# A change to a kernel

A Trainium2 kernel in Tile. Each change is traced through the code before it is run; then its result is given, and at the end why.

## The reference

~~~python
import numpy as np
def setup_inputs():
    batch, heads, seq, dim = (8, 12, 1024, 64)
    return {'Q': np.random.randn(batch, heads, seq, dim).astype(np.float32), 'K': np.random.randn(batch, heads, seq, dim).astype(np.float32), 'V': np.random.randn(batch, heads, seq, dim).astype(np.float32), 'stride': 64}
def reference(Q: np.ndarray, K: np.ndarray, V: np.ndarray, stride: int) -> np.ndarray:
    batch, heads, seq, dim = Q.shape
    scale = 1.0 / np.sqrt(dim)
    result = np.zeros_like(V)
    for i in range(seq):
        attend_positions = np.arange(0, seq, stride)
        q = Q[:, :, i:i + 1, :].copy()
        k = K[:, :, attend_positions, :].copy()
        v = V[:, :, attend_positions, :].copy()
        scores = np.einsum('bhqd,bhkd->bhqk', q, k) * scale
        weights = np.exp(scores - np.max(scores, axis=-1, keepdims=True))
        weights = weights / (np.sum(weights, axis=-1, keepdims=True) + 1e-10)
        result[:, :, i, :] = np.einsum('bhqk,bhkd->bhqd', weights, v)[:, :, 0, :]
    return result.astype(np.float32)
import numpy as _np_drawn
_drawn = setup_inputs
def setup_inputs():
    _np_drawn.random.seed(228257001)
    return _drawn()
~~~

## The kernel

This version passes the check below.

~~~python
import dataclasses
import math
from contextlib import ExitStack
import concourse.bass as bass
import concourse.tile as tile
from concourse import bass_utils, mybir
from concourse._compat import with_exitstack
FP32 = mybir.dt.float32
BF16 = mybir.dt.bfloat16
I16 = mybir.dt.int16
I32 = mybir.dt.int32
AF = mybir.ActivationFunctionType
ALU = mybir.AluOpType
def _ap_with(ap: bass.AP, new_ap, extra_offset: int = 0) -> bass.AP:
    return dataclasses.replace(
        ap, ap=[list(p) for p in new_ap], offset=ap.offset + extra_offset
    )
def _copy(nc, out: bass.AP, in_: bass.AP):
    sides = [
        mybir.BassSymbolicTensorAccessPattern(
            ap=side.ap, dtype=side.dtype, bass_ap=side,
            is_dma=True, for_custom_bir_dma=True,
        )
        for side in (in_, out)
    ]
    return nc.sync.add_instruction(
        mybir.InstDMACopy(
            name=nc.get_next_instruction_name(), engine=mybir.EngineType.SP,
            ins=sides[:1], outs=sides[1:], queue="qSPDynamicHW",
            mode="Copy",
        )
    )
class Program:
    ENGINES = ("PE", "DVE", "ACT", "POOL", "SP")
    def __init__(self, nc, tc):
        self.nc, self.tc, self.ops = nc, tc, []
        self.writer, self.readers = {}, {}
    def op(self, engine, fn, reads=(), writes=(), after=(), lane=None):
        i = len(self.ops)
        deps, own = set(after), set()
        for k in reads:
            deps.add(self.writer.get(k))
            own.add(self.writer.get(k))
        for k in writes:
            deps.update(self.readers.get(k, ()))
            deps.add(self.writer.get(k))
            own.add(self.writer.get(k))
        deps.discard(None)
        for k in reads:
            self.readers.setdefault(k, []).append(i)
        for k in writes:
            self.writer[k], self.readers[k] = i, []
        self.ops.append(dict(engine=engine, fn=fn, lane=lane or engine, deps=deps, own=own))
        return i
    def plan(self):
        known = {e: {} for e in self.ENGINES}
        before = {e: {} for e in self.ENGINES}
        signals = set()
        for i, o in enumerate(self.ops):
            e, waits = o["engine"], []
            for d in sorted(o["deps"], reverse=True):
                p = self.ops[d]
                if p["lane"] == e and (e == "PE" or d not in o["own"]):
                    continue
                if known[e].get(p["lane"], -1) >= d:
                    continue
                waits.append(d)
                for k, v in p["done"].items():
                    known[e][k] = max(known[e].get(k, -1), v)
            o["waits"] = waits
            signals.update(waits)
            done = dict(known[e])
            if o["lane"] == e:
                for k, v in before[e].items():
                    done[k] = max(done.get(k, -1), v)
                before[e] = done
            done[o["lane"]] = i
            o["done"] = done
        counts = {}
        for i, o in enumerate(self.ops):
            transfer = o["lane"] != o["engine"]
            o["step"] = 16 if transfer else int(i in signals)
            if o["step"]:
                counts[o["lane"]] = counts.get(o["lane"], 0) + o["step"]
            o["count"] = counts.get(o["lane"], 0)
        return counts
    def emit(self):
        nc = self.nc
        engines = {
            "PE": nc.tensor, "DVE": nc.vector, "ACT": nc.scalar,
            "POOL": nc.gpsimd, "SP": nc.sync,
        }
        counts = self.plan()
        sems = {lane: self.tc.alloc_semaphore(f"at_{lane}") for lane in counts}
        with self.tc.tile_critical(no_gpsimd_drain=True):
            for o in self.ops:
                for d in o["waits"]:
                    p = self.ops[d]
                    engines[o["engine"]].wait_ge(sems[p["lane"]], p["count"])
                r = o["fn"]()
                if o["step"]:
                    r.then_inc(sems[o["lane"]], o["step"])
            for lane, n in counts.items():
                if lane.startswith("out"):
                    nc.sync.wait_ge(sems[lane], n)
@with_exitstack
def kernel_body(
    ctx: ExitStack,
    tc: tile.TileContext,
    Q: bass.AP,
    K: bass.AP,
    V: bass.AP,
    stride: int,
    out: bass.AP,
):
    nc = tc.nc
    B, H, S, D = Q.shape
    NK = S // stride
    scale = 1.0 / math.sqrt(D)
    P = 128
    HG = 4
    NG = B * H // HG
    NC = NG // 2
    SD = S * D
    KW = P + NK
    assert B * H == NG * HG and S == 1024 and D == 64 and NK == 16
    QBUFS = 10
    OBUFS = 8
    sb = ctx.enter_context(tc.tile_pool(name="sb", bufs=1))
    ps = ctx.enter_context(tc.tile_pool(name="ps", bufs=1, space=bass.MemoryType.PSUM))
    k_raw = sb.tile([P, NC, D], FP32, name="k_raw")
    v_raw = sb.tile([P, NC, D], FP32, name="v_raw")
    qn = [sb.tile([P, 32 * D], FP32, name=f"qn{i}") for i in range(QBUFS)]
    out_sb = [sb.tile([P, 4, 8, D], FP32, name=f"out_sb{i}") for i in range(OBUFS)]
    qb = [sb.tile([P, 32 * D], BF16, name=f"qb{i}") for i in range(2)]
    qt = [sb.tile([P, 32 * D], BF16, name=f"qt{i}") for i in range(2)]
    rec = [sb.tile([P, 8, 4], FP32, name=f"rec{i}") for i in range(2)]
    w_all = sb.tile([P, 3, 8, P], BF16, name="w_all")
    v_all = sb.tile([P, 3, 4 * D + 4], BF16, name="v_all")
    w_bufs, v_bufs = [w_all[:, i] for i in range(3)], [v_all[:, i] for i in range(3)]
    k_t = sb.tile([P, NG, 2, KW], BF16, name="k_t")
    k_bf = sb.tile([P, NC, D], BF16, name="k_bf")
    k_r = sb.tile([P, NC, D], BF16, name="k_r")
    v_bf = sb.tile([P, NC, D], BF16, name="v_bf")
    v_rep = sb.tile([P, NC, 2, D], BF16, name="v_rep")
    identity = sb.tile([P, P], BF16, name="identity")
    perm_v = sb.tile([P, 2, 2, 2, 2, NK], BF16, name="perm_v")
    ahead4 = sb.tile([P, 4], I16, name="ahead4")
    slot4 = sb.tile([P, 4], I16, name="slot4")
    s_sel = sb.tile([P, 4], BF16, name="s_sel")
    mask = sb.tile([P, 4, D], BF16, name="mask")
    sc_ps = [ps.tile([P, 512], FP32, name=f"sc{i}") for i in range(2)]
    o_ps = [ps.tile([P, 3, 512], FP32, name=f"o{i}") for i in range(2)]
    prog = Program(nc, tc)
    op = prog.op
    sc_turn, o_turn, stored = [0], [0], {}
    def load(g):
        n = P if g < 2 else 32
        op("SP", lambda: _copy(
            nc, qn[g % QBUFS],
            _ap_with(Q, [[HG * SD // n, n], [1, HG * SD // n]], g * HG * SD),
        ), writes=[f"qn{g % QBUFS}"], lane=f"q{g % QBUFS}")
    kv_src = [[stride * D, P], [2 * HG * SD, NC], [1, D]]
    def load_rows(name, tile_, src):
        op("SP", lambda: nc.sync.dma_start(tile_, _ap_with(src, kv_src)),
           writes=[name], lane=name)
    load_rows("k_raw", k_raw, K)
    load(0)
    load_rows("v_raw", v_raw, V)
    for g in range(1, QBUFS):
        load(g)
    op("POOL", lambda: nc.gpsimd.iota(ahead4, pattern=[[-16, 4]], base=64, channel_multiplier=1),
       writes=["ahead4"])
    op("POOL", lambda: nc.gpsimd.memset(identity, 0.0), writes=["identity"])
    op("POOL", lambda: nc.gpsimd.affine_select(
        out=identity, in_=identity, compare_op=ALU.not_equal, fill=1.0, base=0,
        pattern=[[-1, P]], channel_multiplier=1,
    ), reads=["identity"], writes=["identity"])
    id_v = identity.rearrange("p (c b a k) -> p c b a k", c=2, b=2, a=2)
    for c in range(2):
        for a in range(2):
            op("POOL", lambda c=c, a=a: nc.gpsimd.tensor_copy(
                out=perm_v[:, c, a],
                in_=id_v[:, c, :, a].unsqueeze(2).to_broadcast([P, 2, 2, NK]),
            ), reads=["identity"], writes=[f"perm{c}{a}"])
    op("DVE", lambda: nc.vector.memset(k_t[:, 0:8], 0.0),
       writes=[f"k_t0{c}{s}" for c in range(2) for s in range(4)])
    op("DVE", lambda: nc.vector.memset(w_all, 0.0),
       writes=[f"w{i}{a}" for i in range(3) for a in range(2)])
    op("POOL", lambda: nc.gpsimd.memset(k_t[:, 8:NG], 0.0),
       writes=[f"k_t{m}{c}{s}" for m in (1, 2) for c in range(2) for s in range(4)])
    op("DVE", lambda: nc.vector.tensor_single_scalar(
        out=slot4, in_=ahead4, scalar=48, op=ALU.bitwise_and
    ), reads=["ahead4"], writes=["slot4"])
    op("DVE", lambda: nc.vector.tensor_single_scalar(
        out=s_sel, in_=slot4, scalar=0, op=ALU.is_equal
    ), reads=["slot4"], writes=["s_sel"])
    op("DVE", lambda: nc.vector.tensor_copy(
        out=v_all[:, :, 4 * D :], in_=s_sel.unsqueeze(1).to_broadcast([P, 3, 4])
    ), reads=["s_sel"], writes=["vs"])
    op("DVE", lambda: nc.vector.tensor_copy(
        out=mask, in_=s_sel.unsqueeze(2).to_broadcast([P, 4, D])
    ), reads=["s_sel"], writes=["mask"])
    def key_rows(m):
        part = slice(4 * m, 4 * m + 4)
        op("ACT", lambda: nc.scalar.copy(k_bf[:, part], k_raw[:, part]),
           reads=["k_raw"], writes=[f"k_bf{m}"])
        op("DVE", lambda: nc.vector.transpose(
            k_r[:, part].rearrange("p n d -> p (n d)").bitcast(I32),
            k_bf[:, part].rearrange("p n d -> p (n d)").bitcast(I32),
        ), reads=[f"k_bf{m}"], writes=[f"k_r{m}"])
    def keys(m, c):
        for s in range(4):
            src, dst, col = 32 * (2 * c + s % 2), 32 * (2 * (s % 2) + s // 2), NK + 32 * s
            e, fn = ("DVE", nc.vector.tensor_copy) if m == 0 and s >= 2 else ("ACT", nc.scalar.copy)
            op(e, lambda fn=fn, s=s, src=src, dst=dst, col=col: fn(
                k_t[dst : dst + 32, 8 * m + c : 8 * m + 8 : 2, :, col : col + NK],
                k_r[src : src + 32, 4 * m : 4 * m + 4].rearrange(
                    "p n (a k f) -> p a n f k", a=2, f=2
                )[:, s // 2],
            ), reads=[f"k_r{m}"], writes=[f"k_t{m}{c}{s}"])
    def sc_buf():
        sc_turn[0] += 1
        return sc_turn[0] % 2
    def value_rows(n):
        for c in range(2):
            b = sc_buf()
            vp = sc_ps[b][:, 0 : NC // 2 * D].rearrange("p (n d) -> p n d", d=D)
            op("PE", lambda vp=vp, c=c: nc.tensor.matmul(
                vp, lhsT=perm_v[:, c].rearrange("p a b e k -> p (a b e k)"),
                rhs=v_bf[:, 6 * n : 6 * n + 6], start=True, stop=True,
            ), reads=["v_bf"] + [f"perm{c}{a}" for a in range(2)],
               writes=[f"sc{b}0", f"sc{b}1"])
            op("DVE", lambda vp=vp, c=c: nc.vector.tensor_copy(
                out=v_rep[:, 6 * n : 6 * n + 6, c], in_=vp
            ), reads=[f"sc{b}0", f"sc{b}1"], writes=[f"v_rep{n}{c}"])
    def values(g):
        v = v_bufs[g % 3]
        op("POOL", lambda: nc.gpsimd.tensor_tensor(
            out=v[:, 0 : 4 * D].rearrange("p (s d) -> p s d", s=4), in0=mask,
            in1=v_rep[:, g // 2, g % 2].unsqueeze(1).to_broadcast([P, 4, D]),
            op=ALU.mult,
        ), reads=["mask", f"v_rep{g // 12}{g % 2}"], writes=[f"v{g % 3}"],
           after=[stored[g - OBUFS]] if g >= OBUFS else [])
    half = 16 * D
    def cast(g):
        q, b = qn[g % QBUFS], qb[g % 2]
        if g >= 4:
            e, fn = ("POOL", nc.gpsimd.tensor_copy) if g % 2 else ("ACT", nc.scalar.copy)
            op(e, lambda: fn(b, q), reads=[f"qn{g % QBUFS}"], writes=[f"qb{g % 2}0", f"qb{g % 2}1"])
            return
        op("POOL", lambda: nc.gpsimd.tensor_copy(out=b[:, 0:half], in_=q[:, 0:half]),
           reads=[f"qn{g % QBUFS}"], writes=[f"qb{g % 2}0"])
        op("ACT", lambda: nc.scalar.copy(b[:, half:], q[:, half:]),
           reads=[f"qn{g % QBUFS}"], writes=[f"qb{g % 2}1"])
    def transpose(g):
        op("DVE", lambda: nc.vector.transpose(qt[g % 2].bitcast(I32), qb[g % 2].bitcast(I32)),
           reads=[f"qb{g % 2}0", f"qb{g % 2}1"], writes=[f"qt{g % 2}"])
    def scores(g):
        s = sc_buf()
        sc, q, w = sc_ps[s], qt[g % 2], w_bufs[g % 3]
        for e in range(2):
            for f in range(2):
                op("PE", lambda e=e, f=f: nc.tensor.matmul(
                    sc, lhsT=k_t[:, g, f, NK * (1 - e) : NK * (1 - e) + P],
                    rhs=_ap_with(
                        q, [q.ap[0], [D, 8], [16 * D, 2], [2, 32]],
                        extra_offset=8 * D * e + f,
                    ),
                    start=e + f == 0, stop=e + f == 2,
                ), reads=[f"qt{g % 2}"] + [f"k_t{g // 8}{g % 2}{i}" for i in range(4)],
                   writes=[f"sc{s}0", f"sc{s}1"])
        for a in range(2):
            wa = w[64 * a : 64 * a + 64]
            op("ACT", lambda a=a, wa=wa: nc.scalar.activation(
                out=_ap_with(wa, [wa.ap[0], [P, 8], [1, 2], [2, 32]], extra_offset=64 * a),
                in_=sc[64 * a : 64 * a + 64].rearrange("p (t x q) -> p t x q", t=8, x=2),
                func=AF.Exp, bias=0.0, scale=scale,
            ), reads=[f"sc{s}{a}"], writes=[f"w{g % 3}{a}"])
    def outputs(g, c):
        i0, n = ((0, 3), (3, 2), (5, 3))[c]
        t = o_turn[0] % 2
        o_turn[0] += 1
        o_buf, o_key, to_key = o_ps[t], f"o{t}", f"out{g % OBUFS}{c}"
        w, v, slot = w_bufs[g % 3], v_bufs[g % 3], out_sb[g % OBUFS]
        for i in range(n):
            op("PE", lambda i=i: nc.tensor.matmul(
                o_buf[:, i, 0 : 4 * D + 4], lhsT=w[:, i0 + i], rhs=v, start=True, stop=True,
            ), reads=[f"w{g % 3}0", f"w{g % 3}1", f"v{g % 3}", "vs"], writes=[o_key])
        r = rec[g % 2][:, i0 : i0 + n]
        o = o_buf[:, 0:n, 0 : 4 * D].rearrange("p i (s d) -> p i s d", s=4)
        to = slot[:, :, i0 : i0 + n].rearrange("p s i d -> p i s d")
        by = r.unsqueeze(3).to_broadcast([P, n, 4, D])
        r_key = f"rec{g % 2}{c}"
        sums = op("DVE", lambda: nc.vector.reciprocal(r, o_buf[:, 0:n, 4 * D : 4 * D + 4]),
                  reads=[o_key], writes=[r_key])
        if c < 2:
            op("DVE", lambda: nc.vector.tensor_tensor(out=to, in0=o, in1=by, op=ALU.mult),
               reads=[o_key, r_key], writes=[to_key])
        else:
            op("ACT", lambda: nc.scalar.copy(to, o), reads=[o_key], writes=[to_key], after=[sums])
            op("POOL", lambda: nc.gpsimd.tensor_tensor(out=to, in0=to, in1=by, op=ALU.mult),
               reads=[to_key, r_key], writes=[to_key])
    def store(g):
        o = out_sb[g % OBUFS]
        stored[g] = op("SP", lambda: _copy(
            nc,
            _ap_with(out, [[16 * D, P], [2 * SD, 2], [1, 16 * D]], g * HG * SD),
            _ap_with(o, [o.ap[0], [1, 1], [1, 32 * D]]),
        ), reads=[f"out{g % OBUFS}{c}" for c in range(3)], lane=f"out{g % OBUFS}")
    key_rows(0)
    keys(0, 0)
    cast(0)
    transpose(0)
    keys(0, 1)
    scores(0)
    cast(1)
    op("DVE", lambda: nc.vector.tensor_copy(out=v_bf, in_=v_raw), reads=["v_raw"], writes=["v_bf"])
    value_rows(0)
    values(0)
    values(1)
    transpose(1)
    cast(2)
    def ahead(g):
        if g + 2 < NG:
            transpose(g + 2)
        if g + 1 < NG:
            scores(g + 1)
        if g + 2 < NG:
            values(g + 2)
        if g + 3 < NG:
            cast(g + 3)
    for g in range(NG):
        if g > 0:
            ahead(g)
        for c in range(3):
            outputs(g, c)
        if g == 0:
            ahead(g)
        if g in (1, 5):
            key_rows(g // 4 + 1)
        if g in (2, 3, 6, 7):
            keys(g // 4 + 1, g % 4 - 2)
        if g == 4:
            value_rows(1)
        store(g)
        if g + QBUFS < NG:
            load(g + QBUFS)
    prog.emit()
_INS = ['Q', 'K', 'V', 'stride']
_OUTS = [((8, 12, 1024, 64), 'float32')]
_NUMBERS = {'stride': 64}
def kernel(**inputs):
    import numpy as _np
    import concourse.bacc as _bacc
    import concourse.tile as _tile
    from concourse import mybir as _mybir
    from concourse.bass_utils import run_bass_kernel_spmd as _run
    nc = _bacc.Bacc("TRN2", target_bir_lowering=False, num_devices=1)
    arrays, args = {}, []
    for name in _INS:
        if name in _NUMBERS:
            args.append(_NUMBERS[name])
            continue
        a = _np.ascontiguousarray(inputs[name])
        if a.dtype.kind in "iu":
            a = a.astype(_np.int64)
        arrays[f"in_{name}_dram"] = a
        args.append(nc.dram_tensor(f"in_{name}_dram", a.shape, _mybir.dt.from_np(a.dtype), kind="ExternalInput").ap())
    for i, (shape, dtype) in enumerate(_OUTS):
        dt = _mybir.dt.from_np(_np.dtype(dtype))
        args.append(nc.dram_tensor(f"out_{i}_dram", shape, dt, kind="ExternalOutput").ap())
    with _tile.TileContext(nc) as tc:
        kernel_body(tc, *args)
    r = _run(nc, [arrays], core_ids=[0])
    got = tuple(r.results[0][f"out_{i}_dram"] for i in range(len(_OUTS)))
    return got[0]
~~~

## The check

Each version is built for the chip and then run in the instruction-level simulator with its race detector on. The run must end, and the outputs must be finite and agree with the reference within bounds. A version can fail by a data race, a semaphore race, a deadlock, NaN or inf, wrong values, a read of memory that it has not written, or a refusal by the build. The simulator fills memory that was never written with NaN and refuses most reads of bytes that still belong to an earlier tile. Tile gives a tile its slot at its first write; tiles of one tag take their slots in the order in which the code first writes them, while other ready work may be reordered; a deadlock over slots is found when the kernel is built.

## Change 1, to the kernel above

~~~diff
--- before.py
+++ after.py
@@ -35,7 +35,7 @@
     def __init__(self, nc, tc):
         self.nc, self.tc, self.ops = nc, tc, []
         self.writer, self.readers = {}, {}
-    def op(self, engine, fn, reads=(), writes=(), after=(), lane=None):
+    def op(self, engine, fn, reads=(), writes=(), after=(), lane=None, gate=None, gates=()):
         i = len(self.ops)
         deps, own = set(after), set()
         for k in reads:
@@ -50,23 +50,40 @@
             self.readers.setdefault(k, []).append(i)
         for k in writes:
             self.writer[k], self.readers[k] = i, []
-        self.ops.append(dict(engine=engine, fn=fn, lane=lane or engine, deps=deps, own=own))
+        self.ops.append(dict(
+            engine=engine, fn=fn, lane=lane or engine, deps=deps, own=own,
+            gate=gate, gates=gates,
+        ))
         return i
     def plan(self):
         known = {e: {} for e in self.ENGINES}
         before = {e: {} for e in self.ENGINES}
         signals = set()
+        carriers = {}
+        for i, o in enumerate(self.ops):
+            if o["gate"]:
+                carriers.setdefault(o["gate"], []).append(i)
+        def learn(e, d):
+            for k, v in self.ops[d]["done"].items():
+                known[e][k] = max(known[e].get(k, -1), v)
         for i, o in enumerate(self.ops):
             e, waits = o["engine"], []
+            if e == "PE":
+                for gate, n in o["gates"]:
+                    assert carriers[gate][n - 1] < i, (i, gate, n)
+                    learn(e, carriers[gate][n - 1])
             for d in sorted(o["deps"], reverse=True):
                 p = self.ops[d]
                 if p["lane"] == e and (e == "PE" or d not in o["own"]):
                     continue
                 if known[e].get(p["lane"], -1) >= d:
                     continue
+                assert e != "PE", ("PE needs more gates", i, d, p["lane"])
+                while self.ops[d]["gate"]:
+                    assert any(self.ops[j]["lane"] == p["lane"] for j in range(d + 1, i)), (i, o, d, p)
+                    d = next(j for j in range(d + 1, i) if self.ops[j]["lane"] == p["lane"])
                 waits.append(d)
-                for k, v in p["done"].items():
-                    known[e][k] = max(known[e].get(k, -1), v)
+                learn(e, d)
             o["waits"] = waits
             signals.update(waits)
             done = dict(known[e])
@@ -79,30 +96,39 @@
         counts = {}
         for i, o in enumerate(self.ops):
             transfer = o["lane"] != o["engine"]
-            o["step"] = 16 if transfer else int(i in signals)
+            o["step"] = 16 if transfer else int(i in signals or o["engine"] == "PE")
+            if o["gate"]:
+                assert not transfer and i not in signals
+                o["step"] = 0
             if o["step"]:
                 counts[o["lane"]] = counts.get(o["lane"], 0) + o["step"]
             o["count"] = counts.get(o["lane"], 0)
-        return counts
-    def emit(self):
+        return counts, list(carriers)
+    def emit(self, pe):
         nc = self.nc
         engines = {
             "PE": nc.tensor, "DVE": nc.vector, "ACT": nc.scalar,
             "POOL": nc.gpsimd, "SP": nc.sync,
         }
-        counts = self.plan()
+        counts, names = self.plan()
         sems = {lane: self.tc.alloc_semaphore(f"at_{lane}") for lane in counts}
+        gates = {name: self.tc.alloc_semaphore(f"gate_{name}") for name in names}
         with self.tc.tile_critical(no_gpsimd_drain=True):
             for o in self.ops:
+                if o["engine"] == "PE":
+                    continue
                 for d in o["waits"]:
                     p = self.ops[d]
                     engines[o["engine"]].wait_ge(sems[p["lane"]], p["count"])
                 r = o["fn"]()
-                if o["step"]:
+                if o["gate"]:
+                    r.then_inc(gates[o["gate"]], 1)
+                elif o["step"]:
                     r.then_inc(sems[o["lane"]], o["step"])
             for lane, n in counts.items():
                 if lane.startswith("out"):
                     nc.sync.wait_ge(sems[lane], n)
+            pe(sems["PE"], gates)
 @with_exitstack
 def kernel_body(
     ctx: ExitStack,
@@ -123,43 +149,44 @@
     NC = NG // 2
     SD = S * D
     KW = P + NK
-    assert B * H == NG * HG and S == 1024 and D == 64 and NK == 16
+    TURN = 4
+    assert B * H == NG * HG and S == 1024 and D == 64 and NK == 16 and NG % TURN == 0
     QBUFS = 10
     OBUFS = 8
     sb = ctx.enter_context(tc.tile_pool(name="sb", bufs=1))
     ps = ctx.enter_context(tc.tile_pool(name="ps", bufs=1, space=bass.MemoryType.PSUM))
+    edge = sb.tile([P, 32], FP32, name="edge")
     k_raw = sb.tile([P, NC, D], FP32, name="k_raw")
     v_raw = sb.tile([P, NC, D], FP32, name="v_raw")
+    k_bf = sb.tile([P, NC, D], BF16, name="k_bf")
+    identity = sb.tile([P, P], BF16, name="identity")
     qn = [sb.tile([P, 32 * D], FP32, name=f"qn{i}") for i in range(QBUFS)]
+    qb = [sb.tile([P, 32 * D], BF16, name=f"qb{i}") for i in range(2)]
     out_sb = [sb.tile([P, 4, 8, D], FP32, name=f"out_sb{i}") for i in range(OBUFS)]
-    qb = [sb.tile([P, 32 * D], BF16, name=f"qb{i}") for i in range(2)]
     qt = [sb.tile([P, 32 * D], BF16, name=f"qt{i}") for i in range(2)]
     rec = [sb.tile([P, 8, 4], FP32, name=f"rec{i}") for i in range(2)]
-    w_all = sb.tile([P, 3, 8, P], BF16, name="w_all")
-    v_all = sb.tile([P, 3, 4 * D + 4], BF16, name="v_all")
-    w_bufs, v_bufs = [w_all[:, i] for i in range(3)], [v_all[:, i] for i in range(3)]
-    k_t = sb.tile([P, NG, 2, KW], BF16, name="k_t")
-    k_bf = sb.tile([P, NC, D], BF16, name="k_bf")
+    w_all = sb.tile([P, 2, 8, P], BF16, name="w_all")
+    v_all = sb.tile([P, 4, 4 * D + 4], BF16, name="v_all")
+    w_bufs, v_bufs = [w_all[:, i] for i in range(2)], [v_all[:, i] for i in range(4)]
+    k_t = sb.tile([P, NG + 1, 2, KW], BF16, name="k_t")
     k_r = sb.tile([P, NC, D], BF16, name="k_r")
     v_bf = sb.tile([P, NC, D], BF16, name="v_bf")
     v_rep = sb.tile([P, NC, 2, D], BF16, name="v_rep")
-    identity = sb.tile([P, P], BF16, name="identity")
     perm_v = sb.tile([P, 2, 2, 2, 2, NK], BF16, name="perm_v")
-    ahead4 = sb.tile([P, 4], I16, name="ahead4")
-    slot4 = sb.tile([P, 4], I16, name="slot4")
     s_sel = sb.tile([P, 4], BF16, name="s_sel")
     mask = sb.tile([P, 4, D], BF16, name="mask")
     sc_ps = [ps.tile([P, 512], FP32, name=f"sc{i}") for i in range(2)]
     o_ps = [ps.tile([P, 3, 512], FP32, name=f"o{i}") for i in range(2)]
     prog = Program(nc, tc)
     op = prog.op
-    sc_turn, o_turn, stored = [0], [0], {}
+    stored = {}
+    blocks = ((0, 3), (3, 2), (5, 3))
     def load(g):
         n = P if g < 2 else 32
         op("SP", lambda: _copy(
             nc, qn[g % QBUFS],
             _ap_with(Q, [[HG * SD // n, n], [1, HG * SD // n]], g * HG * SD),
-        ), writes=[f"qn{g % QBUFS}"], lane=f"q{g % QBUFS}")
+        ), writes=[f"qn{g % QBUFS}{h}" for h in range(2)], lane=f"q{g % QBUFS}")
     kv_src = [[stride * D, P], [2 * HG * SD, NC], [1, D]]
     def load_rows(name, tile_, src):
         op("SP", lambda: nc.sync.dma_start(tile_, _ap_with(src, kv_src)),
@@ -169,8 +196,6 @@
     load_rows("v_raw", v_raw, V)
     for g in range(1, QBUFS):
         load(g)
-    op("POOL", lambda: nc.gpsimd.iota(ahead4, pattern=[[-16, 4]], base=64, channel_multiplier=1),
-       writes=["ahead4"])
     op("POOL", lambda: nc.gpsimd.memset(identity, 0.0), writes=["identity"])
     op("POOL", lambda: nc.gpsimd.affine_select(
         out=identity, in_=identity, compare_op=ALU.not_equal, fill=1.0, base=0,
@@ -183,110 +208,101 @@
                 out=perm_v[:, c, a],
                 in_=id_v[:, c, :, a].unsqueeze(2).to_broadcast([P, 2, 2, NK]),
             ), reads=["identity"], writes=[f"perm{c}{a}"])
-    op("DVE", lambda: nc.vector.memset(k_t[:, 0:8], 0.0),
-       writes=[f"k_t0{c}{s}" for c in range(2) for s in range(4)])
+    op("DVE", lambda: nc.vector.memset(k_t, 0.0),
+       writes=[f"k_t{m}{c}{s}" for m in range(2) for c in range(2) for s in range(4)],
+       gate="scaled")
     op("DVE", lambda: nc.vector.memset(w_all, 0.0),
-       writes=[f"w{i}{a}" for i in range(3) for a in range(2)])
-    op("POOL", lambda: nc.gpsimd.memset(k_t[:, 8:NG], 0.0),
-       writes=[f"k_t{m}{c}{s}" for m in (1, 2) for c in range(2) for s in range(4)])
-    op("DVE", lambda: nc.vector.tensor_single_scalar(
-        out=slot4, in_=ahead4, scalar=48, op=ALU.bitwise_and
-    ), reads=["ahead4"], writes=["slot4"])
-    op("DVE", lambda: nc.vector.tensor_single_scalar(
-        out=s_sel, in_=slot4, scalar=0, op=ALU.is_equal
-    ), reads=["slot4"], writes=["s_sel"])
-    op("DVE", lambda: nc.vector.tensor_copy(
-        out=v_all[:, :, 4 * D :], in_=s_sel.unsqueeze(1).to_broadcast([P, 3, 4])
-    ), reads=["s_sel"], writes=["vs"])
-    op("DVE", lambda: nc.vector.tensor_copy(
+       writes=[f"w{i}{a}" for i in range(2) for a in range(2)], gate="scaled")
+    op("DVE", lambda: nc.vector.tensor_reduce(
+        out=s_sel, in_=identity.rearrange("p (h s k) -> p s h k", h=2, s=4),
+        op=ALU.max, axis=mybir.AxisListType.XY,
+    ), reads=["identity"], writes=["s_sel"])
+    op("POOL", lambda: nc.gpsimd.tensor_copy(
+        out=v_all[:, :, 4 * D :], in_=s_sel.unsqueeze(1).to_broadcast([P, 4, 4])
+    ), reads=["s_sel"], writes=["ones"])
+    op("POOL", lambda: nc.gpsimd.tensor_copy(
         out=mask, in_=s_sel.unsqueeze(2).to_broadcast([P, 4, D])
     ), reads=["s_sel"], writes=["mask"])
+    halves = (slice(0, 4), slice(4, NC))
     def key_rows(m):
-        part = slice(4 * m, 4 * m + 4)
+        part = halves[m]
         op("ACT", lambda: nc.scalar.copy(k_bf[:, part], k_raw[:, part]),
            reads=["k_raw"], writes=[f"k_bf{m}"])
         op("DVE", lambda: nc.vector.transpose(
             k_r[:, part].rearrange("p n d -> p (n d)").bitcast(I32),
             k_bf[:, part].rearrange("p n d -> p (n d)").bitcast(I32),
         ), reads=[f"k_bf{m}"], writes=[f"k_r{m}"])
-    def keys(m, c):
-        for s in range(4):
-            src, dst, col = 32 * (2 * c + s % 2), 32 * (2 * (s % 2) + s // 2), NK + 32 * s
-            e, fn = ("DVE", nc.vector.tensor_copy) if m == 0 and s >= 2 else ("ACT", nc.scalar.copy)
-            op(e, lambda fn=fn, s=s, src=src, dst=dst, col=col: fn(
-                k_t[dst : dst + 32, 8 * m + c : 8 * m + 8 : 2, :, col : col + NK],
-                k_r[src : src + 32, 4 * m : 4 * m + 4].rearrange(
-                    "p n (a k f) -> p a n f k", a=2, f=2
-                )[:, s // 2],
-            ), reads=[f"k_r{m}"], writes=[f"k_t{m}{c}{s}"])
-    def sc_buf():
-        sc_turn[0] += 1
-        return sc_turn[0] % 2
+    def keys(m, c, s):
+        part = halves[m]
+        src, dst, col = 32 * (2 * c + s % 2), 32 * (2 * (s % 2) + s // 2), NK + 32 * s
+        e, fn = ("POOL", nc.gpsimd.tensor_copy) if m == 0 and s >= 2 else ("ACT", nc.scalar.copy)
+        op(e, lambda: fn(
+            k_t[dst : dst + 32, 2 * part.start + c : 2 * part.stop : 2, :, col : col + NK],
+            k_r[src : src + 32, part].rearrange(
+                "p n (a k f) -> p a n f k", a=2, f=2
+            )[:, s // 2],
+        ), reads=[f"k_r{m}"] + ["mask", "turn"] * (e == "POOL"),
+           writes=[f"k_t{m}{c}{s}"] + ["turn"] * (e == "POOL"), gate="copied" if (m, c, s) == (0, 1, 1) else None)
+    def value_sums(n):
+        rows = o_ps[n][:, 0:2, 0 : NC // 2 * D].rearrange("p c (n d) -> p c n d", d=D)
+        for c in range(2):
+            r = nc.tensor.matmul(
+                rows[:, c], lhsT=perm_v[:, c].rearrange("p a b e k -> p (a b e k)"),
+                rhs=v_bf[:, 6 * n : 6 * n + 6], start=True, stop=True,
+            )
+        return r
     def value_rows(n):
-        for c in range(2):
-            b = sc_buf()
-            vp = sc_ps[b][:, 0 : NC // 2 * D].rearrange("p (n d) -> p n d", d=D)
-            op("PE", lambda vp=vp, c=c: nc.tensor.matmul(
-                vp, lhsT=perm_v[:, c].rearrange("p a b e k -> p (a b e k)"),
-                rhs=v_bf[:, 6 * n : 6 * n + 6], start=True, stop=True,
-            ), reads=["v_bf"] + [f"perm{c}{a}" for a in range(2)],
-               writes=[f"sc{b}0", f"sc{b}1"])
-            op("DVE", lambda vp=vp, c=c: nc.vector.tensor_copy(
-                out=v_rep[:, 6 * n : 6 * n + 6, c], in_=vp
-            ), reads=[f"sc{b}0", f"sc{b}1"], writes=[f"v_rep{n}{c}"])
+        op("PE", None, reads=["v_bf"] + [f"perm{c}{a}" for c in range(2) for a in range(2)],
+           writes=[f"o{n}"], gates=[("value", 1)])
+        rows = o_ps[n][:, 0:2, 0 : NC // 2 * D].rearrange("p c (n d) -> p c n d", d=D)
+        op("DVE", lambda: nc.vector.tensor_copy(
+            out=v_rep[:, 6 * n : 6 * n + 6].rearrange("p n c d -> p c n d"), in_=rows
+        ), reads=[f"o{n}"], writes=[f"v_rep{n}"])
     def values(g):
-        v = v_bufs[g % 3]
+        v = v_bufs[g % 4]
         op("POOL", lambda: nc.gpsimd.tensor_tensor(
             out=v[:, 0 : 4 * D].rearrange("p (s d) -> p s d", s=4), in0=mask,
             in1=v_rep[:, g // 2, g % 2].unsqueeze(1).to_broadcast([P, 4, D]),
             op=ALU.mult,
-        ), reads=["mask", f"v_rep{g // 12}{g % 2}"], writes=[f"v{g % 3}"],
-           after=[stored[g - OBUFS]] if g >= OBUFS else [])
+        ), reads=["mask", "v_rep0", "v_rep1"], writes=[f"v{g % 4}"], gate="masked")
     half = 16 * D
     def cast(g):
         q, b = qn[g % QBUFS], qb[g % 2]
-        if g >= 4:
-            e, fn = ("POOL", nc.gpsimd.tensor_copy) if g % 2 else ("ACT", nc.scalar.copy)
-            op(e, lambda: fn(b, q), reads=[f"qn{g % QBUFS}"], writes=[f"qb{g % 2}0", f"qb{g % 2}1"])
+        op("ACT", lambda: nc.scalar.copy(b[:, half:], q[:, half:]),
+           reads=[f"qn{g % QBUFS}1"], writes=[f"qb{g % 2}1"])
+        op("POOL", lambda: nc.gpsimd.tensor_copy(out=b[:, 0:half], in_=q[:, 0:half]),
+           reads=[f"qn{g % QBUFS}0"] + [f"qb{g % 2}1"] * (g >= 3) + ["turn"] * (g < 2), writes=[f"qb{g % 2}0"])
+    def transpose(g):
+        k_in = {0: "00", 1: "01", 8: "10", 9: "11"}.get(g)
+        op("DVE", lambda: nc.vector.transpose(qt[g % 2].bitcast(I32), qb[g % 2].bitcast(I32)),
+           reads=[f"qb{g % 2}0", f"qb{g % 2}1"] + [f"k_t{k_in}{s}" for s in range(4) if k_in],
+           writes=[f"qt{g % 2}"], gate="turned")
+    def scores(g):
+        s = g % 2
+        op("PE", None,
+           reads=[f"qt{g % 2}"] + [f"k_t{int(min(g, NG - 1) >= 8)}{g % 2}{i}" for i in range(4)],
+           writes=[f"sc{s}0", f"sc{s}1"], gates=[("turned", g + 1)])
+        if g == NG:
             return
-        op("POOL", lambda: nc.gpsimd.tensor_copy(out=b[:, 0:half], in_=q[:, 0:half]),
-           reads=[f"qn{g % QBUFS}"], writes=[f"qb{g % 2}0"])
-        op("ACT", lambda: nc.scalar.copy(b[:, half:], q[:, half:]),
-           reads=[f"qn{g % QBUFS}"], writes=[f"qb{g % 2}1"])
-    def transpose(g):
-        op("DVE", lambda: nc.vector.transpose(qt[g % 2].bitcast(I32), qb[g % 2].bitcast(I32)),
-           reads=[f"qb{g % 2}0", f"qb{g % 2}1"], writes=[f"qt{g % 2}"])
-    def scores(g):
-        s = sc_buf()
-        sc, q, w = sc_ps[s], qt[g % 2], w_bufs[g % 3]
-        for e in range(2):
-            for f in range(2):
-                op("PE", lambda e=e, f=f: nc.tensor.matmul(
-                    sc, lhsT=k_t[:, g, f, NK * (1 - e) : NK * (1 - e) + P],
-                    rhs=_ap_with(
-                        q, [q.ap[0], [D, 8], [16 * D, 2], [2, 32]],
-                        extra_offset=8 * D * e + f,
-                    ),
-                    start=e + f == 0, stop=e + f == 2,
-                ), reads=[f"qt{g % 2}"] + [f"k_t{g // 8}{g % 2}{i}" for i in range(4)],
-                   writes=[f"sc{s}0", f"sc{s}1"])
+        sc, w = sc_ps[s], w_bufs[g % 2]
         for a in range(2):
             wa = w[64 * a : 64 * a + 64]
             op("ACT", lambda a=a, wa=wa: nc.scalar.activation(
                 out=_ap_with(wa, [wa.ap[0], [P, 8], [1, 2], [2, 32]], extra_offset=64 * a),
                 in_=sc[64 * a : 64 * a + 64].rearrange("p (t x q) -> p t x q", t=8, x=2),
                 func=AF.Exp, bias=0.0, scale=scale,
-            ), reads=[f"sc{s}{a}"], writes=[f"w{g % 3}{a}"])
+            ), reads=[f"sc{s}{a}"], writes=[f"w{g % 2}{a}"], gate="raised" if a else None,
+               after=[stored[g - OBUFS]] if a and g >= OBUFS else [])
     def outputs(g, c):
-        i0, n = ((0, 3), (3, 2), (5, 3))[c]
-        t = o_turn[0] % 2
-        o_turn[0] += 1
+        t = (3 * g + c) % 2
         o_buf, o_key, to_key = o_ps[t], f"o{t}", f"out{g % OBUFS}{c}"
-        w, v, slot = w_bufs[g % 3], v_bufs[g % 3], out_sb[g % OBUFS]
-        for i in range(n):
-            op("PE", lambda i=i: nc.tensor.matmul(
-                o_buf[:, i, 0 : 4 * D + 4], lhsT=w[:, i0 + i], rhs=v, start=True, stop=True,
-            ), reads=[f"w{g % 3}0", f"w{g % 3}1", f"v{g % 3}", "vs"], writes=[o_key])
+        i0, n = blocks[c]
+        op("PE", None, reads=[f"w{g % 2}0", f"w{g % 2}1", f"v{g % 4}", "ones"], writes=[o_key],
+           gates=[
+               [("raised", g + 1), ("masked", g + 1), ("scaled", 2 * g + 2)],
+               [("copied", g + 1)], [("scaled", 2 * g + 3)],
+           ][c])
+        slot = out_sb[g % OBUFS]
         r = rec[g % 2][:, i0 : i0 + n]
         o = o_buf[:, 0:n, 0 : 4 * D].rearrange("p i (s d) -> p i s d", s=4)
         to = slot[:, :, i0 : i0 + n].rearrange("p s i d -> p i s d")
@@ -296,9 +312,10 @@
                   reads=[o_key], writes=[r_key])
         if c < 2:
             op("DVE", lambda: nc.vector.tensor_tensor(out=to, in0=o, in1=by, op=ALU.mult),
-               reads=[o_key, r_key], writes=[to_key])
+               reads=[o_key, r_key], writes=[to_key], gate="scaled")
         else:
-            op("ACT", lambda: nc.scalar.copy(to, o), reads=[o_key], writes=[to_key], after=[sums])
+            op("ACT", lambda: nc.scalar.copy(to, o), reads=[o_key], writes=[to_key, f"copy{g}"],
+               after=[sums])
             op("POOL", lambda: nc.gpsimd.tensor_tensor(out=to, in0=to, in1=by, op=ALU.mult),
                reads=[to_key, r_key], writes=[to_key])
     def store(g):
@@ -309,44 +326,84 @@
             _ap_with(o, [o.ap[0], [1, 1], [1, 32 * D]]),
         ), reads=[f"out{g % OBUFS}{c}" for c in range(3)], lane=f"out{g % OBUFS}")
     key_rows(0)
-    keys(0, 0)
+    for s in range(4):
+        keys(0, 0, s)
     cast(0)
     transpose(0)
-    keys(0, 1)
+    for s in range(4):
+        keys(0, 1, s)
     scores(0)
     cast(1)
-    op("DVE", lambda: nc.vector.tensor_copy(out=v_bf, in_=v_raw), reads=["v_raw"], writes=["v_bf"])
+    op("POOL", lambda: nc.gpsimd.tensor_copy(out=v_bf, in_=v_raw), reads=["v_raw"],
+       writes=["v_bf"], gate="value")
     value_rows(0)
+    transpose(1)
+    value_rows(1)
     values(0)
     values(1)
-    transpose(1)
     cast(2)
-    def ahead(g):
+    for g in range(NG):
         if g + 2 < NG:
             transpose(g + 2)
-        if g + 1 < NG:
-            scores(g + 1)
+        if g + 3 < NG:
+            cast(g + 3)
         if g + 2 < NG:
             values(g + 2)
-        if g + 3 < NG:
-            cast(g + 3)
-    for g in range(NG):
-        if g > 0:
-            ahead(g)
+        scores(g + 1)
         for c in range(3):
             outputs(g, c)
-        if g == 0:
-            ahead(g)
-        if g in (1, 5):
-            key_rows(g // 4 + 1)
-        if g in (2, 3, 6, 7):
-            keys(g // 4 + 1, g % 4 - 2)
-        if g == 4:
-            value_rows(1)
+        if g == 1:
+            key_rows(1)
+        if 2 <= g < 6:
+            for i in range(2 * g - 4, 2 * g - 2):
+                keys(1, i // 4, i % 4)
+        op("ACT", lambda: nc.scalar.nop(), reads=[f"copy{g}"], gate="copied")
+        if g == NG - 2:
+            op("DVE", lambda: nc.vector.nop(), gate="turned")
         store(g)
         if g + QBUFS < NG:
             load(g + QBUFS)
-    prog.emit()
+    def pe_stream(done, gates):
+        pe = nc.tensor
+        def score_products(g, k):
+            for e in range(2):
+                for f in range(2):
+                    r = pe.matmul(
+                        sc_ps[g % 2], lhsT=k_t[:, k, f, NK * (1 - e) : NK * (1 - e) + P],
+                        rhs=_ap_with(
+                            qt[g % 2], [qt[g % 2].ap[0], [D, 8], [16 * D, 2], [2, 32]],
+                            extra_offset=8 * D * e + f,
+                        ),
+                        start=e + f == 0, stop=e + f == 2,
+                    )
+            r.then_inc(done, 1)
+        pe.wait_ge(gates["turned"], 1)
+        score_products(0, 0)
+        pe.wait_ge(gates["value"], 1)
+        for n in range(2):
+            value_sums(n).then_inc(done, 1)
+        with pe.Fori(0, NG // TURN) as turn:
+            for j in range(TURN):
+                pe.wait_ge(gates["turned"], j + 2)
+                score_products(j + 1, turn * TURN + (j + 1))
+                for c, (i0, n) in enumerate(blocks):
+                    if c == 0:
+                        pe.wait_ge(gates["raised"], j + 1)
+                        pe.wait_ge(gates["masked"], j + 1)
+                    if c == 1:
+                        pe.wait_ge(gates["copied"], j + 1)
+                    else:
+                        pe.wait_ge(gates["scaled"], 2 * j + 2 + c // 2)
+                    for i in range(n):
+                        r = pe.matmul(
+                            o_ps[(3 * j + c) % 2][:, i, 0 : 4 * D + 4],
+                            lhsT=w_bufs[j % 2][:, i0 + i], rhs=v_bufs[j % 4],
+                            start=True, stop=True,
+                        )
+                    r.then_inc(done, 1)
+            for name, n in (("turned", 1), ("raised", 1), ("masked", 1), ("scaled", 2), ("copied", 1)):
+                pe.sem_inc(gates[name], -n * TURN)
+    prog.emit(pe_stream)
 _INS = ['Q', 'K', 'V', 'stride']
 _OUTS = [((8, 12, 1024, 64), 'float32')]
 _NUMBERS = {'stride': 64}
~~~

### Trace

**1. Hunks in order.**
- `Program`: ops may carry a `gate` semaphore instead of their lane count. PE ops only learn from `gates`, under the assert "PE needs more gates". PE is emitted by `pe(...)`.
- Tiles: unused `edge`, `w_all` 2 slots, `v_all` 4 slots, `k_t` NG+1 rows.
- `load`: keys `qn..0/1`.
- Setup: one `k_t` memset and the `w_all` memset on gate `scaled`; `s_sel` from `tensor_reduce`; `mask` and ones on POOL.
- `keys`: two halves; for m=0, s>=2 the engine goes from DVE to POOL.
- `value_rows`: PSUM `o_ps[n]`, banks 0:2.
- `transpose`, `scores`, `outputs`: gates `turned`, `raised`, `masked`, `scaled`, `copied`.
- Main loop: new order, an ACT nop and a DVE nop as carriers.
- `pe_stream`: `Fori` of 6 turns, 4 groups each, `sem_inc` by negative amounts.

**2. `s_sel`.** The old value: (p+64−16s)&48==0, so s == (p//16)%4. The new value: column = h·64+s·16+k, max over h,k of the identity row, which is 1 at s=(p%64)//16. They match. `ALU.max` accumulates nothing in bf16. `identity` is written by POOL and read under its key.

**3. `value_sums`.** Each c writes 384 fp32 into its own bank with start and stop. The DVE copy maps "p n c d -> p c n d" onto `rows`, as the old `v_rep[:, 6n:6n+6, c]` did. `v_bf` is now a POOL cast from SBUF to SBUF, which is legal.

**4. PE done count.** The plan order is scores(0), value 0, value 1, then scores(g+1) and three outputs per g. The stream issues the same order, one `then_inc(done, 1)` per planned op. scores(24) reads `k_t[:, 24]`, zeroed by the memset, and `qt[0]`. Its gate is ("turned", 25): 24 transposes plus the DVE nop. That nop is traced at g=22, before scores(24) at g=23, so the carrier assert holds.

**5. Gate numbers against the loop.** For g=4t+j, each turn subtracts 4 (8 for `scaled`).
- `turned`: j+2+4t = g+2, as planned for scores(g+1).
- `raised`, `masked`, `copied`: g+1.
- `scaled`, c=0: 2g+2. With two memsets first, carrier 2g+2 is the multiply of (g−1, c=1). Outputs(g,0) uses buffer g%2; (g−1,1) used (3g−2)%2 = g%2. Correct.
- c=2: 2g+3 is the multiply of (g,0), same buffer.
- c=1: buffer (g+1)%2, last read by the ACT copy of (g−1,2). Carrier g+1 of `copied` is nop(g−1), which reads `copy{g-1}`. That is an own dependency, so ACT waits on its lane count before the nop. The Trainium skill, "PSUM — Partial Sum Buffer", warns that an increment on a trailing nop is no completion signal. Here the explicit wait supplies completion, and the copy runs `after=[sums]`, covering the reciprocal.

**6. Does PE know that exp(g−1) left `sc`?** scores(g+1) overwrites `sc[(g+1)%2]`, read by exp(g−1). PE learned that carrier at outputs(g−1,0), through ("raised", g). For scores(1), `sc1` has no earlier reader. For g=0, outputs(0,0) overwrites `o0` after the `v_rep0` copy; values(0) reads `v_rep0` and `v_rep1`, so ("masked", 1) covers both copies. `ones` precedes values(0) on POOL and is covered with it.

**7. Waits on ops that carry a gate.** These are moved to the next ungated op of the lane, which must exist before i.
- The `k_t` memset moves past the `w_all` memset to the reduce, traced before keys(0,0,0).
- cast(g+3) ACT needs transpose(g+1); the reciprocals of iteration g−1 follow it. cast(2) needs transpose(0); the `v_rep0` copy follows it.
- store(g) reads the gated multiply (g,1); the reciprocal of (g,2) follows.
- transpose(1) needs gated keys(0,1,1); the next ACT op is exp(0) a=0, ungated, which waits for scores(0), which needs only transpose(0). No cycle.
- The `mask` copy and POOL keys: own dependencies, ungated.

**8. Store protection.** The wait on stored[g−8] moved to exp(g) a=1. Every writer of `out_sb[g%8]` follows PE outputs(g,·), which waits `raised` g+1, and `done` carries that knowledge. The slot is covered.

**9. Negative increments.** At the end of turn t, PE subtracts after its own waits have passed, so no gate falls below zero: `turned` holds at least 5 and loses 4; `scaled` holds at least 9 and loses 8. Each gate has one waiter, PE, and one incrementing engine (`turned`, `scaled`: DVE; `raised`, `copied`: ACT; `masked`: POOL). Producers may increment before or after the subtraction, and the sum is the same. No `wait_ge` can be met by a different increment than planned. Whether the detector flags a producer's increment unordered with this subtraction, the Trainium skill does not say. This stays a possible semaphore race.

**10. The moved key copies.** The old line chose `("DVE", nc.vector.tensor_copy) if m == 0 and s >= 2`; the new one chooses `("POOL", nc.gpsimd.tensor_copy)`. The partitions are `src = 32*(2c + s%2)` and `dst = 32*(2(s%2) + s//2)`:
- c=0, s=2: src 0, dst 32.
- c=0, s=3: src 32, dst 96.
- c=1, s=2: src 64, dst 32.
- c=1, s=3: src 96, dst 96.

Is a shifted copy legal on this engine? The Trainium skill, "GPSIMD Engine Reference", states that core k owns partitions 16k to 16k+15 for ordinary compute, and describes one read and one write port per core. It does not state that a copy with different input and output start partitions is refused. The added `turn` key chains these copies one after another, and `mask` orders them after setup. Three of four copies cross quadrants with 32 partitions at 32-aligned starts. No line shows a refusal, so this stays open as a possible build refusal or wrong placement.

**11. Second half of keys.** halves[1] = 4:12; `k_t` slice 8+c:24:2 gives 8 rows against 8 rows of `k_r`. i runs 0..7 over g=2..5: c=0 by g=3, c=1 by g=5. transpose(8) is traced at g=6 and reads `k_t10*`; transpose(9) at g=7 reads `k_t11*`. PE learns both through `turned`. The memset ordering for these ACT writes is known from step 7.

**12. Dynamic operand.** `k_t[:, k, f, ...]` with `k = turn*4 + j+1` ranges 1..24, inside NG+1 rows. The offset is in the free dimension. `o_ps`, `w_bufs[j%2]` and `v_bufs[j%4]` repeat with period 4, consistent with g. `stop=e+f==2` never fires for e+f=2 except the last product, unchanged. SBUF grows by under 1 KiB; PSUM stays at 8 banks.

**13. Slot reuse.** exp(g+1) writes `w[(g+1)%2]`, read by outputs(g−1); exp waits on scores(g+1), later on PE, and matmuls complete in order (the Trainium skill, "TensorE: Matmul & The Clock Gate"). values(g+2) overwrites the slot read by outputs(g−2), an ordinary dependency in `plan`.

**14. Weighing.** No printed line yields a certain fault. Possible ones, in order of meeting: a build refusal of the cross-quadrant POOL copies or of the register-indexed weights, then a semaphore complaint at the subtraction. The riskiest new access is the PE overwrite of `o_ps` for c=1, closed by the nop's `reads=[f"copy{g}"]` wait. The version should pass.

Verdict before the run: it passes the check (chance of passing: 57 in 100).

### Result

The version failed with a data race.

~~~text
RaceCondition: Serialization hazard (Pool instruction with Q7 core 4 reading SBUF partitions 64-79 then Pool instruction with Q7 core 0 reading SBUF partitions 64-79): the earlier instruction is Pool instruction #16 and engine Pool is only synchronized with Pool instructions through #15 when the current instruction issues; two Q7 cores both reading, or both writing, the same 16 SBUF partitions at the same time can corrupt data and hang the Pool engine (seen on trn2 hardware). Make the Pool engine wait for the earlier instruction's completion before it issues the current one.
Earlier instruction:
I-150 :  PL TensorCopy wait:S[at_q0]>=16 out=[dt.bfloat16@qb0_76_set:[[2048, 128], [1, 1024]]] in=[dt.float32@qn0_66_set:[[2048, 128], [1, 1024]]]  update:S[at_POOL]++1
Current instruction:
I-156 :  PL TensorCopy out=[dt.bfloat16@k_t_92_set+230768:[[7200, 32], [576, 4], [144, 2], [1, 16]]] in=[dt.bfloat16@k_r_93_set+49184:[[768, 32], [64, 4], [1, 2], [2, 16]]]  update:S[at_POOL]++1
~~~

## Trying a fix

Pool instruction #16 is the lower half of cast(0), writing `qb0`. It starts at partition 0, so Q7 core 4 reads partitions 64-79. The current instruction is keys(0, 1, 2), with `src` 64 and `dst` 32; cores count from the operand's start, so core 0 reads 64-79. Pool is synchronized only through #15. Change 1 moved these copies to POOL and gave cast(0) only a read of `turn`. The copy's write of `turn` puts that reader in `deps` but not in `own`, so `plan` skips it on the same lane. The repair must supply a completion wait between the two. Making the cast write `turn` puts it in `own` for the next copy, without changing same-lane waits of every other key. cast(1) shares this line.

~~~diff
--- before.py
+++ after.py
@@ -272,5 +272,6 @@
            reads=[f"qn{g % QBUFS}1"], writes=[f"qb{g % 2}1"])
         op("POOL", lambda: nc.gpsimd.tensor_copy(out=b[:, 0:half], in_=q[:, 0:half]),
-           reads=[f"qn{g % QBUFS}0"] + [f"qb{g % 2}1"] * (g >= 3) + ["turn"] * (g < 2), writes=[f"qb{g % 2}0"])
+           reads=[f"qn{g % QBUFS}0"] + [f"qb{g % 2}1"] * (g >= 3) + ["turn"] * (g < 2),
+           writes=[f"qb{g % 2}0"] + ["turn"] * (g < 2))
     def transpose(g):
         k_in = {0: "00", 1: "01", 8: "10", 9: "11"}.get(g)
~~~

keys(0, 1, 2) now waits for cast(0), keys(0, 1, 3) waits for keys(0, 1, 2), and cast(1) waits for that one. Later Pool work starts at partition 0, so its core mapping agrees. The wait points backwards in one queue and closes no cycle; cast(0) carries no gate and was already a signal. Space is unchanged. The remaining risk is a second fault hidden so far, chiefly a complaint about the gate subtractions or the register-indexed weights. Chance of passing: 84 in 100.

The patched version passed the check.

The run confirms the missing wait: writing `turn` in the cast orders `keys(0, 1, 2)` after `cast(0)`, and the check passes, though the patched version was not run on a chip. It cures the fault and gives up the overlap of these two. Only the wait of `keys(0, 1, 2)` for `cast(0)` is new; `keys(0, 1, 3)` and `cast(1)` had theirs before. The write in `cast(1)` orders nothing, since no later op names `turn`.

## Why change 1 failed

The deciding rule comes from the message: two Q7 cores must not both read, or both write, the same 16 partitions at once, even in different tensors, as `qn0` and `k_r` are. The message reports corruption and hangs on trn2; a chip was not run. Before the change these four copies ran on DVE, and the POOL compute instructions all started at partition 0, so each partition kept its core.

The trace in hindsight. Step 10 reached the moved copies and asked only whether a shifted copy is legal. It closed the ordering with "The added `turn` key chains these copies one after another", and did not look at what sits between them on POOL: the trace order is `keys(0, 0, s)`, `cast(0)`, `transpose(0)`, `keys(0, 1, s)`. The page cited in step 10 also warns that consecutive Pool instructions are no barrier between cores, and that warning was not applied. Step 10's fixed map, core k on partitions 16k to 16k+15, is false for copies that do not start at partition 0. Step 14's "No printed line yields a certain fault" is therefore false.

Step 12's "SBUF grows by under 1 KiB" is false: 576 + 520 + 128 − 2048 = −824 bytes per partition, before `ahead4` and `slot4` go. Step 7 also lists moved waits that `plan` does not emit: for `store(g)` the wait on the POOL multiply of (g,2) already covers the multiply of (g,1), and for `transpose(1)` the wait on the ACT half of `cast(1)` already covers `keys(0, 1, 1)`. For the `k_t` memset, the copies' wait for the DVE transpose that writes `k_r0` covers it. For `cast(2)`, ACT knows `transpose(0)` from the wait of `exp(0)` for `scores(0)`. For the ACT half of `cast(g+3)` with g at least 1, the earlier wait for the reciprocal of (g−1,2) covers `transpose(g+1)`; only `cast(3)` emits a moved wait, and it goes to the `v_rep1` copy. None of this bears on the failure.

The suspicions of step 14 (shifted copies, register-indexed weights, negative `sem_inc`) remain in the patched version, so the check accepts them.

To carry over. When an instruction whose operand starts at another partition than those of its POOL neighbours moves to POOL, shifted or not, count the cores from each operand's start partition. Wherever two different cores would both read, or both write, the same 16 partitions in two of these instructions, confirm that a completion wait or an explicit drain orders the two. Where an ordering key such as `turn` is used, check that the planner keeps same-engine write-after-read edges, or that every member of the chain writes the key.
